# A change to a kernel

A Trainium2 kernel in raw Bass. Each change is traced through the code before it is run; then its result is given, and at the end why.

## The inputs

From the reference program:

~~~python
D_MODEL = 1024
BATCH = 1
SEQ = 512
DEPTH = 1
CHUNK = 64
Q_BLOCK = 128
ROPE_THETA = 500000.0
NORM_EPS = 1e-6
A_HEADS = 8
A_HEAD_DIM = 64
IDX_HEADS = 8
IDX_DIM = 64
TOPK_KEYS = 256
B_HEADS = 4
B_QK_DIM = 64
B_V_DIM = 2 * B_QK_DIM
ROT_DIM = A_HEAD_DIM // 4
N_EXPERTS = 32
TOP_EXPERTS = 4
D_EXPERT = 1024
SWIGLU_LIMIT = 7.0
SWIGLU_ALPHA = 1.702
MOE_BLOCK = 128
SPLITS = (A_HEADS * A_HEAD_DIM,
          A_HEAD_DIM,
          A_HEAD_DIM,
          IDX_HEADS * IDX_DIM,
          IDX_DIM,
          IDX_HEADS,
          B_HEADS * 2 * B_QK_DIM,
          B_HEADS * 2 * B_QK_DIM,
          B_HEADS * B_V_DIM)
D_IN = sum(SPLITS)
SPLIT_OFFSETS = np.cumsum(SPLITS)[:-1].tolist()
D_MIX = A_HEADS * A_HEAD_DIM + B_HEADS * B_V_DIM
kernel_name = 'hybrid_dsa_diffattn_moe_block'
_drawn_inputs = setup_inputs
def setup_inputs(seed: int = 0) -> dict:
    key = jax.random.key(seed)
    ks = jax.random.split(key, 24)
    f32 = jnp.float32
    L = DEPTH
    nrm = lambda k, shape, scale: jax.random.normal(k, shape, f32) * scale
    gain = lambda k, shape: 1.0 + 0.02 * jax.random.normal(k, shape, f32)
    x = jax.random.normal(ks[0], (BATCH, SEQ, D_MODEL), f32)
    offsets = jax.random.randint(ks[1], (BATCH, 1), 0, 4096) * CHUNK
    positions = (offsets + jnp.arange(SEQ)[None, :]).astype(jnp.int32)
    return {
        'x': x,
        'positions': positions,
        'g_attn': gain(ks[2], (L, D_MODEL)),
        'w_in': nrm(ks[3], (L, D_MODEL, D_IN), D_MODEL ** -0.5),
        'g_qa': gain(ks[4], (L, A_HEAD_DIM)),
        'g_ka': gain(ks[5], (L, A_HEAD_DIM)),
        'g_idx_k': gain(ks[6], (L, IDX_DIM)),
        'lambda_q1': nrm(ks[7], (L, B_QK_DIM), 0.1),
        'lambda_k1': nrm(ks[8], (L, B_QK_DIM), 0.1),
        'lambda_q2': nrm(ks[9], (L, B_QK_DIM), 0.1),
        'lambda_k2': nrm(ks[10], (L, B_QK_DIM), 0.1),
        'g_qb': gain(ks[11], (L, B_QK_DIM)),
        'g_kb': gain(ks[12], (L, B_QK_DIM)),
        'g_subln': gain(ks[13], (L, B_V_DIM)),
        'w_o': nrm(ks[14], (L, D_MIX, D_MODEL), D_MIX ** -0.5),
        'g_ffn': gain(ks[15], (L, D_MODEL)),
        'w_router': nrm(ks[16], (L, D_MODEL, N_EXPERTS), D_MODEL ** -0.5),
        'b_router': nrm(ks[17], (L, N_EXPERTS), 0.01),
        'w_gu': nrm(ks[18], (L, N_EXPERTS, D_MODEL, 2 * D_EXPERT), D_MODEL ** -0.5),
        'b_gu': nrm(ks[19], (L, N_EXPERTS, 2 * D_EXPERT), 0.02),
        'w_down': nrm(ks[20], (L, N_EXPERTS, D_EXPERT, D_MODEL), D_EXPERT ** -0.5),
        'b_down': nrm(ks[21], (L, N_EXPERTS, D_MODEL), 0.02),
    }
def setup_inputs(seed=0):
    import zlib
    import numpy as np
    out = dict(_drawn_inputs(seed))
    spreads = {}
    factors = {'g_qa': 4.275,
     'g_ka': 6.712,
     'lambda_k2': 12.84,
     'b_gu': 5.723,
     'b_down': 6.583,
     'b_router': 3.193,
     'g_kb': 2.79}
    for name, (base, spread) in spreads.items():
        noise = np.random.default_rng([zlib.crc32(name.encode()), seed]).standard_normal(out[name].shape)
        drawn = base * np.exp(spread * noise) if base else spread * noise
        out[name] = __import__('jax').numpy.asarray(drawn.astype(out[name].dtype))
    for name, factor in factors.items():
        out[name] = (out[name] * factor).astype(out[name].dtype)
    return out
~~~

## The kernel

This version passes the check below. Parts that the changes do not touch are left out, as marked.

~~~python
import math
from contextlib import ExitStack
import numpy as np
import concourse.bass as bass
from concourse import mybir
ALU = mybir.AluOpType
ACT = mybir.ActivationFunctionType
AX = mybir.AxisListType
F32 = mybir.dt.float32
F32R = mybir.dt.float32r
BF16 = mybir.dt.bfloat16
I32 = mybir.dt.int32
U32 = mybir.dt.uint32
P = 128
SEQ, D = 512, 1024
T = SEQ // P
KD = D // P
# ... lines 18 to 20 left out
HA, HI, HB, HD = 8, 8, 4, 64
# ... lines 22 to 24 left out
E, TOPE, DE = 32, 4, 1024
LIMIT, ALPHA = 7.0, 1.702
LAM_INIT = 0.8 - 0.6 * math.exp(0.0)
FAR = 2 ** 14
# ... lines 29 to 40 left out
WIDTH = [sum(n for _, n in c[1]) for c in CHUNKS] + [512, 512]
ITEMS = [(c, t) for c in range(len(CHUNKS)) for t in range(T) if not (CHUNKS[c][0] == "iq" and t == 0)]
# ... lines 43 to 131 left out
def number(kinds, count=lambda st: 1):
    at, out = 0, {}
    for st in PLAN:
        if st[0] in kinds:
# ... lines 136 to 146 left out
SCORE = number(("iscore", "score"))
PROD = number(("turn_p",))
HEADED = [u for u in range(len(ITEMS)) if has_heads(u)]
NORMED = [u for u in HEADED if CHUNKS[ITEMS[u][0]][0] != "iq"]
N_TOPK_SCORES = HI * (T - 1)
NG, ND = KD, KD // 2
NCH = NG + ND
# ... lines 154 to 159 stand in the diff
          w_gu, b_gu, w_down, b_down, out):
    with ExitStack() as ctx:
        at = {"free": 16512}
        def place(name, shape, dt, offset=None):
            size = int(np.prod(shape[1:])) * mybir.dt.size(dt)
            size = -(-size // 32) * 32
            if offset is None:
                offset = at["free"]
                at["free"] += size
            return nc.alloc_sbuf_tensor_at(name, shape, dt, offset=offset).ap()
        def sem(name):
            return ctx.enter_context(nc.semaphore(name))
        base = at["free"]
        W0 = place("W0", [P, 2, KD, 512], F32R)
        QA = place("QA", [P, HA, SEQ], F32R)
        W1 = place("W1", [P, 2, KD, 512], F32R)
        HT = place("HT", [P, 2, KD, SEQ], F32R)
        QB = place("QB", [P, 2 * HB, SEQ], F32R)
# ... lines 178 to 180 left out
        VB = place("VB", [P, T, 512], F32)
# ... lines 182 to 187 stand in the diff
        kept = at["free"]
        xs = place("xs", [P, T, D], F32, offset=base + 32768)
        squares = place("squares", [P, T, D], F32, offset=base + 49152)
        KB = W0
        IQ = QB
# ... lines 193 to 202 left out
        whl = place("whl", [P, HL, 2, 2048], F32R, offset=base + 49152)
# ... lines 204 to 211 stand in the diff
        xg1 = place("xg1", [P, D], F32, offset=o_qb + 45056)
        ysb = place("ysb", [P, D], F32, offset=o_qb + 50176)
        xg0 = place("xg0", [P, D], F32, offset=o_qb + 54272)
        xg = [xg0, xg1]
        oh = place("oh", [P, 2, T, P], BF16, offset=o_qb + 82944)
# ... lines 217 to 224 stand in the diff
        gden = place("gden", [P, T, E], F32, offset=o_qb + 62464)
        kef = place("kef", [P, T, E], F32, offset=o_qb + 62976)
        ident = place("ident", [P, P], F32)
# ... lines 228 to 260 left out
        iota = place("iota", [P, P], F32)
# ... lines 262 to 270 stand in the diff
        passed = place("passed", [P, 2 * E], U32)
# ... lines 272 to 278 stand in the diff
        GU, DN, TP = 0, 4, 6
# ... lines 280 to 311 left out
        score_ps = sem("score_ps")
# ... lines 313 to 328 left out
        x1_root = sem("x1_root")
# ... lines 330 to 335 left out
        picked = sem("picked")
# ... lines 337 to 342 stand in the diff
        chunk_hi = sem("chunk_hi")
        chunk_lo = sem("chunk_lo")
        chunk_used = sem("chunk_used")
        slots_ok = sem("slots_ok")
        pick_ok = sem("pick_ok")
        idx_ps = sem("idx_ps")
        idx_ok = sem("idx_ok")
        gates_ok = sem("gates_ok")
        gate_ps = sem("gate_ps")
# ... lines 352 to 359 stand in the diff
        xT_hi = sem("xT_hi")
# ... lines 361 to 369 left out
        yrow_ok = sem("yrow_ok")
        scattered = sem("scattered")
        round_step = sem("round_step")
        def rows_of(t):
            return slice(t * P, (t + 1) * P)
# ... lines 375 to 390 left out
        def split_w_lo(eng, m):
# ... lines 392 to 394 left out
            eng.tensor_tensor(b[:, 1], piece(m), b[:, 0].bitcast(F32), ALU.subtract).then_inc(w_lo, 1)
# ... lines 396 to 418 left out
        def wait_raw(eng, u):
            v = u - 4
            if v >= 0 and has_heads(v):
                eng.wait_ge(heads_lo, HEADED.index(v) + 1)
        def wait_stack(eng, u):
            k = HEADED.index(u)
            last = k - 1 if is_key(u) or (k and is_key(HEADED[k - 1])) else k - 2
# ... lines 426 to 428 left out
        def turned_heads(u, j):
            t = ITEMS[u][1]
            cols = rows_of(t)
# ... lines 432 to 438 left out
            dst = {"iq": IQ, "aq": QA, "bq": QB}[name]
# ... lines 440 to 465 left out
        def is0(r):
            return isinstance(r, int) and r == 0
        def after(eng, s, value):
            if not (isinstance(value, int) and value <= 0):
                eng.wait_ge(s, value)
# ... lines 471 to 474 left out
        def chunks():
            for i in range(E + 1):
                for c in range(NG if i < E else 0):
                    yield i, c
                for c in range(NG, NCH if i else NG):
# ... lines 480 to 482 left out
        def chunk_src(e, c):
            if c < NG:
                return w_gu[0, e, c * P:(c + 1) * P, :]
            return w_down[0, e].rearrange("(q j p) n -> q p j n", q=ND, j=2)[c - NG]
        def slot_ps(j):
# ... lines 488 to 493 stand in the diff
            after(eng, chunk_lo, PER_ROUND * r + n - RAW + 1)
            eng.dma_start(w if c < NG else w.rearrange("p (j n) -> p j n", j=2), chunk_src(e, c)) \
               .then_inc(landed[n % RAW], 16)
        def split_hi(act, r, e, c):
            n = chunk_no(e, c)
            act.wait_ge(landed[n % RAW], 16 * (PER_ROUND // RAW * r + n // RAW + 1))
            after(act, chunk_used, PER_ROUND * r + n - HL + 1)
            act.activation(whl[:, n % HL, 0, :], wraw[n % RAW], ACT.Copy).then_inc(chunk_hi, 1)
        def split_lo(eng, r, e, c):
            n = chunk_no(e, c)
            eng.wait_ge(chunk_hi, done(r, e, c))
            eng.tensor_tensor(whl[:, n % HL, 1, :], wraw[n % RAW], whl[:, n % HL, 0, :].bitcast(F32),
                              ALU.subtract).then_inc(chunk_lo, 1)
# ... lines 507 to 514 left out
        def _(sp):
            for t in range(T):
                sp.dma_start(xs[:, t, :], x[0, rows_of(t), :]).then_inc(x_in[t], 16)
            for m in range(4 * (WO + 2)):
# ... lines 519 to 528 left out
                if m == 3:
                    for dst, row in small:
                        sp.dma_start(dst, row, allow_slow_non_contiguous=True).then_inc(small_in, 16)
# ... lines 532 to 534 left out
            for t in range(T):
                if t >= 1:
                    sp.wait_ge(logit_ps, t)
                if t == T - 1:
                    sp.wait_ge(score_ps, SCORE["all"])
                    for h in range(2):
                        sp.dma_start(bg_raw[E * h:E * h + E, 0:2 * DE], b_gu[0]).then_inc(bg_in, 16)
                        sp.dma_start(bg_raw[E * h:E * h + E, 2 * DE:3 * DE], b_down[0]).then_inc(bg_in, 16)
                sp.dma_start(xres, x[0, rows_of(t), :]).then_inc(xres_in, 16)
# ... lines 544 to 547 left out
                sp.dma_start(out[0, rows_of(t), :], x1).then_inc(rows_out, 16)
                sp.wait_ge(h2_ok, t + 1)
                sp.dma_start(hd[rows_of(t), :], h2).then_inc(rows_out, 16)
# ... lines 551 to 559 left out
        def _(pool):
            steps = [0]
            def link(ins):
                steps[0] += 1
                ins.then_inc(pool_step, 1)
                pool.wait_ge(pool_step, steps[0])
            link(pool.memset(ident, 0.0))
            link(pool.affine_select(out=ident, in_=ident, compare_op=ALU.not_equal, fill=1.0, base=0,
                                    pattern=[[-1, P]], channel_multiplier=1))
            link(pool.tensor_copy(identb, ident))
# ... lines 570 to 575 left out
            link(pool.affine_select(out=tri, in_=ones, compare_op=ALU.is_gt, fill=0.0, base=0,
                                    pattern=[[1, P]], channel_multiplier=-1))
# ... lines 578 to 586 stand in the diff
            link(pool.affine_select(out=pick, in_=pick, compare_op=ALU.not_equal, fill=1.0, base=-E,
                                    pattern=[[-1, E + 1]], channel_multiplier=1))
# ... lines 589 to 591 left out
            for st in PLAN:
# ... lines 593 to 596 left out
                elif st[0] == "norm" and st[1] in NORMED:
                    u = st[1]
                    _, view = heads_of(u)
                    pool.wait_ge(scaled, NORMED.index(u) + 1)
                    pool.tensor_tensor(view, view, gain_of(u), ALU.mult).then_inc(gained, 1)
                elif st[0] == "sums" and st[1] in NORMED:
                    u = st[1]
                    n, _ = heads_of(u)
                    k = NORMED.index(u)
# ... lines 606 to 612 left out
                elif st[0] == "mix_norm":
                    pool.wait_ge(yroot, st[1] + 1)
                    link(pool.tensor_tensor(yB, yB, rstd[:, 4, 0:HB].unsqueeze(2)
# ... lines 616 to 621 stand in the diff
            pool.wait_ge(logit_ok, T)
            pool.memset(xg[0], 0.0).then_inc(xg_clear, 1)
# ... lines 624 to 628 left out
            def gather(r, j):
                pool.wait_ge(idx_ok, E * r + j + 1)
                after(pool, xT_ps, 2 * E * r + 2 * max(j - 1, 0))
                if not is0(r):
                    pool.tensor_tensor(passed[:, j:j + 1], zero, zero, ALU.add).then_inc(passed_ok, 1)
# ... lines 634 to 656 stand in the diff
        def _(act):
            act.dma_start(gcol, g_attn[0].rearrange("(k p) -> p k", p=P), allow_slow_non_contiguous=True) \
# ... lines 659 to 663 left out
            for st in PLAN:
# ... lines 665 to 687 left out
                elif kind == "proj":
# ... lines 689 to 692 left out
                    dst = raw[:, u % 4, 0:n] if has_heads(u) else VB[:, ITEMS[u][1], :]
# ... lines 694 to 697 left out
                elif kind == "split_heads":
# ... lines 699 to 707 left out
                    else:
                        act.activation(stk[:, k % 2, 0:n, 0:HD], view, ACT.Copy).then_inc(heads_hi, 1)
                elif kind == "turn_heads":
                    u = st[1]
                    if name_of(u) == "bq":
                        act.wait_ge(score_ps, N_TOPK_SCORES)
                    if name_of(u) == "bk":
                        act.wait_ge(projected, ITEM_NO[(WO - 2, T - 1)] + 1)
                    for j in range(turns_in(st)):
                        g = TURN[st] + j
                        act.wait_ge(turned, g + 1)
                        dst = turned_heads(u, j)[1]
# ... lines 720 to 722 left out
                        act.activation(dst, src, ACT.Copy).then_inc(turn_read[g % 2], 1)
                elif kind == "iscore":
                    v, w = SCORE[st], keys_of(st[1])
                    act.wait_ge(score_ps, v + 1)
# ... lines 727 to 774 left out
                elif kind == "turn_y":
                    t = st[1]
                    for j in range(2):
# ... lines 778 to 781 left out
                        act.activation(yT[:, 0, 4 * j:4 * j + 4, :],
                                       tbank(g).rearrange("p (k n) -> p k n", k=4), ACT.Copy) \
                           .then_inc(hi_ok, 1)
                elif kind == "setup":
                    act.wait_ge(angles, 1)
                    act.activation(sinr[:, :, HALF:ROT], ang, ACT.Sin).then_inc(sines, 1)
                    act.activation(cosr[:, :, 0:HALF], cyc, ACT.Sin).then_inc(sines, 1)
# ... lines 789 to 794 stand in the diff
                    act.wait_ge(acc_ps, T)
# ... lines 796 to 800 left out
                elif kind == "turn_h2":
# ... lines 802 to 807 left out
                    act.activation(h2T[:, 4 * j:4 * j + 4, :], tbank(g + j)
                                   .rearrange("p (k n) -> p k n", k=4), ACT.Copy).then_inc(turn_read[0], 1)
# ... lines 810 to 812 left out
            def slots(r, j):
                if is0(r) and j == 0:
# ... lines 815 to 817 left out
                after(act, gate_ps, E * r + j - 1 if j or not is0(r) else 0)
                after(act, slots_ok, E * r + j)
# ... lines 820 to 822 left out
                act.wait_ge(ohd_ok, E * r + j + 1)
# ... lines 824 to 833 stand in the diff
                    act.wait_ge(xT_ps, 2 * E * r + 2 * j + b + 1)
                    act.activation(xT[:, 0, 4 * b:4 * b + 4, :],
                                   ps[:, TP + b, :].rearrange("p (k n) -> p k n", k=4), ACT.Copy) \
                       .then_inc(xT_hi, 1)
            def turn_a_hi(r, e):
                after(act, chunk_used, PER_ROUND * r if e == 0 else done(r, e - 1, NCH - 1))
                for b in range(2):
                    act.wait_ge(aT_ps, 2 * E * r + 2 * e + b + 1)
                    act.activation(aT[:, 0, 4 * b:4 * b + 4, :],
                                   ps[:, TP + b, :].rearrange("p (k n) -> p k n", k=4), ACT.Copy) \
                       .then_inc(aT_hi, 1)
            def sigmoid(r, e):
                act.wait_ge(chunk_used, done(r, e, NG - 1))
                after(act, act_ok, E * r + e)
                act.activation(acts[:, 0, :].rearrange("p (a n) -> p a n", a=2), ps[:, GU:GU + 2, :], ACT.Sigmoid,
                               scale=ALPHA).then_inc(sig_ok, 1)
# ... lines 850 to 869 stand in the diff
                        pick_gu(r, 1)
                sigmoid(r, 0)
                turn_x_hi(r, 1)
                for i in range(1, E):
                    for c in range(NG):
# ... lines 875 to 880 left out
                            slots(r, i + 2)
# ... lines 882 to 889 stand in the diff
                    if i + 1 < E:
                        turn_x_hi(r, i + 1)
                    split_hi(act, r, i - 1, NCH - 1)
# ... lines 893 to 899 stand in the diff
            more_rounds(act, act_round)
        @block.vector
        def _(dve):
            steps = [0]
            def link(ins):
                steps[0] += 1
                ins.then_inc(dve_step, 1)
                dve.wait_ge(dve_step, steps[0])
            dve.wait_ge(x_sum, T)
            dve.tensor_scalar(ss[:, 4, 0:T], ss[:, 3, 0:T], 1.0 / D, EPS, ALU.mult, ALU.add).then_inc(x_mean, 1)
            for st in PLAN:
                kind = st[0]
                if kind == "turn_h":
                    k, g = st[1], TURN[st]
                    dve.wait_ge(hi_ok, SPLIT[st] + 1)
                    dve.scalar_tensor_tensor(out=HT[:, 1, k, :], in0=tbank(g), scalar=gcol[:, k:k + 1],
                                             in1=HT[:, 0, k, :].bitcast(F32), op0=ALU.mult,
                                             op1=ALU.subtract).then_inc(turn_read[g % 2], 1)
# ... lines 918 to 921 left out
                elif kind == "sums":
# ... lines 923 to 929 left out
                    if u in NORMED:
# ... lines 931 to 938 left out
                        dve.tensor_scalar(ss[:, k % 4, 0:n], ss[:, k % 4, 0:n], 1.0 / HD, EPS, ALU.mult,
                                          ALU.add).then_inc(summed, 1)
# ... lines 941 to 947 left out
                elif kind == "rope":
# ... lines 949 to 951 left out
                    if u in NORMED:
                        dve.wait_ge(gained, NORMED.index(u) + 1)
# ... lines 954 to 964 left out
                elif kind == "split_heads":
# ... lines 966 to 969 left out
                    if is_key(u):
                        for half_ in range(2):
                            cols = slice(half_ * HD, (half_ + 1) * HD)
# ... lines 973 to 979 left out
                elif kind == "iscore":
                    _, t, h = st
                    v, w = SCORE[st], keys_of(t)
                    dst = work[:, t - 1, 0:w]
# ... lines 984 to 1004 left out
                elif kind == "score":
                    n, v = st[1], SCORE[st]
                    t, j = n // 16, n % 16
                    dve.wait_ge(score_ps, v + 1)
# ... lines 1009 to 1024 left out
                elif kind == "mix_b":
# ... lines 1026 to 1028 left out
                    dve.tensor_scalar(ss[:, 4, 0:HB], ss[:, 4, 0:HB], 1.0 / (2 * HD), EPS, ALU.mult,
                                      ALU.add).then_inc(yss, 1)
# ... lines 1031 to 1046 left out
                elif kind == "setup":
# ... lines 1048 to 1052 left out
                    for scale in (2.0 ** 15, 1.0):
                        link(dve.tensor_scalar(cyc, ang, 1.0 / (2 * math.pi * scale), ROUND_BY, ALU.mult, ALU.add))
                        link(dve.tensor_scalar(cyc, cyc, ROUND_BY, None, ALU.subtract))
                        for part in TWO_PI:
                            link(dve.scalar_tensor_tensor(out=ang, in0=cyc, scalar=-part * scale, in1=ang,
                                                          op0=ALU.mult, op1=ALU.add))
                    link(dve.tensor_scalar(ang, ang, PI_BELOW, -PI_BELOW, ALU.min, ALU.max))
                    link(dve.scalar_tensor_tensor(out=cyc, in0=ang, scalar=-1.0, in1=ang, op0=ALU.mult, op1=ALU.max))
                    dve.tensor_scalar(cyc, cyc, -1.0, math.pi / 2, ALU.mult, ALU.add).then_inc(angles, 1)
                    link(dve.tensor_tensor(lamv[:, 0:2, :], lamv[:, 0:2, :], lamv[:, 2:4, :], ALU.mult))
                    dve.tensor_reduce(lams[:, 2:4], lamv[:, 0:2, :], AX.X, ALU.add).then_inc(lam_in, 1)
# ... lines 1064 to 1066 left out
                    link(dve.tensor_tensor(lams[:, 4:5], lams[:, 1:2], lams[:, 0:1], ALU.subtract))
                    link(dve.tensor_scalar(lams[:, 4:5], lams[:, 4:5], -LAM_INIT, None, ALU.add))
                    dve.wait_ge(sines, 2)
                    dve.tensor_scalar(sinr[:, :, 0:HALF], sinr[:, :, HALF:ROT], -1.0, None, ALU.mult)
                    link(dve.tensor_copy(cosr[:, :, HALF:ROT], cosr[:, :, 0:HALF]))
                elif kind == "biases":
                    dve.wait_ge(bg_in, 64)
                    dve.tensor_scalar(bg_raw[:, DE:2 * DE], bg_raw[:, DE:2 * DE], 1.0, None, ALU.add) \
                       .then_inc(bg_ok, 1)
                    dve.wait_ge(bg_hi, 1)
                    dve.tensor_tensor(bgs[E:2 * E, :], bg_raw[E:2 * E, :], bgs[E:2 * E, :].bitcast(F32),
                                      ALU.subtract).then_inc(bg_ok, 1)
                elif kind == "post":
# ... lines 1080 to 1084 left out
                    dve.tensor_tensor(x1.rearrange("p (a n) -> p a n", a=2), ps[:, ACC:ACC + 2, :],
                                      xres.rearrange("p (a n) -> p a n", a=2), ALU.add).then_inc(x1_ok, 1)
# ... lines 1087 to 1091 left out
                elif kind == "post_norm":
                    t = st[1]
                    dve.wait_ge(x1_root, t + 1)
# ... lines 1095 to 1104 left out
                elif kind == "route":
# ... lines 1106 to 1109 left out
                    dve.tensor_tensor(lg[:, t, :], ps[:, ACC, 0:E], brt, ALU.add).then_inc(logit_ok, 1)
# ... lines 1111 to 1113 left out
            dve.tensor_tensor(gate, top8[:, :, 0:TOPE], top8[:, :, 0:1].to_broadcast([P, T, TOPE]),
                              ALU.subtract).then_inc(gates_in, 1)
# ... lines 1116 to 1124 left out
            link(dve.scalar_tensor_tensor(out=kef, in0=ps[:, TP + 1, 0:T * E].rearrange("p (t e) -> p t e", t=T),
                                          scalar=1.0, in1=selm, op0=ALU.add, op1=ALU.mult))
            link(dve.tensor_scalar(rank[:, :, 0:E], kef, -1.0, None, ALU.add))
            link(dve.tensor_reduce(cmax, ps[:, TP + 1, T * E:(T + 1) * E], AX.X, ALU.max))
            dve.tensor_copy(cnt, cmax).then_inc(routed, 1)
            def spread_gates():
                dve.wait_ge(gates_exp, 1)
                link(dve.tensor_reduce(gsum, gate, AX.X, ALU.add))
                link(dve.reciprocal(gsum, gsum))
                link(dve.tensor_tensor(gate, gate, gsum.unsqueeze(2).to_broadcast([P, T, TOPE]), ALU.mult))
                link(dve.tensor_tensor(onek.rearrange("p t k e -> p (t k) e"),
                                       one.rearrange("p t k e -> p (t k) e"),
# ... lines 1137 to 1142 stand in the diff
                        ins.then_inc(gates_ok, 1)
                    else:
# ... lines 1145 to 1156 stand in the diff
                    dve.wait_ge(xT_hi, 2 * E * r + 2 * j + b + 1)
                    dve.tensor_tensor(xT[:, 1, 4 * b:4 * b + 4, :],
# ... lines 1159 to 1164 stand in the diff
                    dve.tensor_tensor(aT[:, 1, 4 * b:4 * b + 4, :],
                                      ps[:, TP + b, :].rearrange("p (k n) -> p k n", k=4),
                                      aT[:, 0, 4 * b:4 * b + 4, :].bitcast(F32), ALU.subtract) \
                       .then_inc(aT_lo, 1)
            def lin(r, e):
                dve.wait_ge(chunk_used, done(r, e, NG - 1))
                dve.tensor_scalar(acts[:, 1, :].rearrange("p (a n) -> p a n", a=2), ps[:, GU + 2:GU + 4, :],
                                  LIMIT + 1.0, 1.0 - LIMIT, ALU.min, ALU.max).then_inc(lin_ok, 1)
            def activate(r, e):
# ... lines 1174 to 1178 left out
                after(dve, aT_ps, 2 * E * r + 2 * e)
                dve.scalar_tensor_tensor(out=acts[:, 2, :].rearrange("p (a n) -> p a n", a=2),
                                         in0=ps[:, GU:GU + 2, :], scalar=LIMIT,
                                         in1=acts[:, 1, :].rearrange("p (a n) -> p a n", a=2),
                                         op0=ALU.min, op1=ALU.mult).then_inc(act_ok, 1)
# ... lines 1184 to 1190 stand in the diff
                if is0(r):
# ... lines 1192 to 1194 left out
                if is0(r):
                    dve.wait_ge(chunk_lo, 2)
                    split_lo(dve, 0, 0, 2)
# ... lines 1198 to 1203 stand in the diff
                turn_x_lo(r, 1)
                activate(r, 0)
                for i in range(1, E):
                    for c in range(NG):
# ... lines 1208 to 1210 left out
                    for c in range(NG, NCH - 1):
                        split_lo(dve, r, i - 1, c)
                        if c == NG + 1 and i + 2 < E:
# ... lines 1214 to 1226 left out
        def _(pe):
# ... lines 1228 to 1239 left out
            for st in PLAN:
# ... lines 1241 to 1243 left out
                elif kind == "proj":
# ... lines 1245 to 1250 left out
                    dst = ps[:, ACC + u % 2, 0:WIDTH[c]]
# ... lines 1252 to 1257 left out
                elif kind == "turn_heads":
                    u = st[1]
                    pe.wait_ge(heads_lo, HEADED.index(u) + 1)
                    for j in range(turns_in(st)):
                        turn(TURN[st] + j, [s_.bitcast(F32) for s_ in turned_heads(u, j)[0]])
                elif kind == "iscore":
# ... lines 1264 to 1269 left out
                    dst = ps[:, S_BANK + v % 2, 0:w]
                    pe.matmul(dst, IQ[:, h, rows_of(t)], KAI[:, 0, 0, 0:w], start=True, stop=False)
                    pe.matmul(dst, IQ[:, h, rows_of(t)], KAI[:, 0, 1, 0:w], start=False, stop=True) \
                      .then_inc(score_ps, 1)
                elif kind == "score":
# ... lines 1275 to 1280 left out
                    dst = ps[:, S_BANK + v % 2, 0:w]
# ... lines 1282 to 1292 left out
                    pe.matmul(dst, q, keys[1], start=False, stop=True).then_inc(score_ps, 1)
# ... lines 1294 to 1300 left out
                elif kind == "values":
# ... lines 1302 to 1309 left out
                    for b in range(t + 1):
                        if which == "B":
                            dst, val = ps[:, OB, h * P:(h + 1) * P], VB[:, b, h * P:(h + 1) * P]
                        else:
                            dst, val = ps[:, OA, h * HD:(h + 1) * HD], VA[:, b, :]
# ... lines 1315 to 1347 left out
            for t in range(T):
                dst = ps[:, TP + 1, t * E:(t + 1) * E]
                for b in range(t):
                    pe.matmul(dst, ones, selb[:, b, :], start=(b == 0), stop=False)
                pe.matmul(dst, tri, selb[:, t, :], start=(t == 0), stop=True)
            for b in range(T):
                ins = pe.matmul(ps[:, TP + 1, T * E:(T + 1) * E], ones, selb[:, b, :], start=(b == 0),
                                stop=(b == T - 1))
            ins.then_inc(rank_ps, 1)
            def find(r, j):
# ... lines 1358 to 1372 stand in the diff
                pe.wait_ge(gslot_ok, E * r + min(j + 2, E))
                after(pe, aT_lo, 2 * E * r + 2 * max(j - 1, 0))
                pe.wait_ge(gathered[j % 2], 16 * (E // 2 * r + j // 2 + 1))
                for b in range(2):
                    for k in range(4):
                        ins = pe.transpose(ps[:, TP + b, k * P:(k + 1) * P],
                                           xg[j % 2][:, (4 * b + k) * P:(4 * b + k + 1) * P], ident)
                    ins.then_inc(xT_ps, 1)
            def turn_a(r, e):
                pe.wait_ge(act_ok, E * r + e + 1)
                for b in range(2):
                    for k in range(4):
# ... lines 1385 to 1390 stand in the diff
                w = whl[:, chunk_no(e, c) % HL].rearrange("p s (j n) -> p s j n", j=nj)
                last = c in (NG - 1, NCH - 1)
                for j in range(nj):
# ... lines 1394 to 1400 stand in the diff
                pe.wait_ge(pick_ok, E * r + i + 1)
                after(pe, act_ok, E * r + i)
                for q, bank in enumerate(banks):
                    ins = pe.matmul(bank, sel_gu, bgs[:, 512 * q:512 * q + 512], start=True, stop=False)
                ins.then_inc(bias_mm, 1)
                pe.wait_ge(xT_lo, 2 * E * r + 2 * i + 2)
                for c in range(NG):
# ... lines 1408 to 1425 stand in the diff
                    chunk_products(r, e, c, [[aT[:, a, k + j, :] for j in range(2)] for a in range(2)], banks)
            def pe_round(r):
                if is0(r):
# ... lines 1429 to 1432 left out
                find(r, 0)
                find(r, 1)
                find_gates(r, 0)
                find_gates(r, 1)
                if is0(r):
# ... lines 1438 to 1469 left out
~~~

## The check

Each version is built for the chip and then run in the instruction-level simulator with its race detector on. The run must end, and the outputs must be finite and agree with the reference within bounds. A version can fail by a data race, a semaphore race, a deadlock, NaN or inf, wrong values, a read of memory that it has not written, or a refusal by the build. The simulator fills memory that was never written with NaN and refuses most reads of bytes that still belong to an earlier tile.

## Change 1, to the kernel above

~~~diff
--- before.py
+++ after.py
@@ -154,6 +154,7 @@
 PER_ROUND = NCH * E
 RAW, HL = 8, 4
 SIG_TOP = 1.0 / (1.0 + math.exp(-ALPHA * LIMIT))
+DENSE_AT = [(0, 3), (0, 5), (0, 7), (1, 1)]
 ROUNDS = SEQ // P
 def build(nc, x, positions, g_attn, w_in, g_qa, g_ka, g_idx_k, lambda_q1, lambda_k1,
           lambda_q2, lambda_k2, g_qb, g_kb, g_subln, w_o, g_ffn, w_router, b_router,
@@ -182,6 +183,7 @@
         VA = place("VA", [P, T, HD], F32)
         raw = place("raw", [P, 4, 512], F32)
         sq = place("sq", [P, 2, 512], F32)
+        o_work = at["free"]
         work = place("work", [P, T - 1, SEQ], F32)
         rel = place("rel", [P, 2, SEQ], F32)
         maskA = place("maskA", [P, T, SEQ], BF16)
@@ -204,8 +206,8 @@
         o_qb = base + 49152 + 65536
         wraw = [place(f"wraw{s}", [P, 2048], F32, offset=base + 8192 * s if s < 6 else o_qb + 66560 + 8192 * (s - 6))
                 for s in range(RAW)]
-        bgs = place("bgs", [2 * E, 3072], F32R, offset=o_qb)
-        bg_raw = place("bg_raw", [2 * E, 3072], F32, offset=o_qb + 12288)
+        bgs = place("bgs", [P, 3072], F32R, offset=o_qb)
+        bg_raw = place("bg_raw", [P, 3072], F32, offset=o_qb + 12288)
         aT = place("aT", [P, 2, KD, P], F32R, offset=o_qb + 16384)
         xT = place("xT", [P, 2, KD, P], F32R, offset=o_qb + 24576)
         acts = place("acts", [P, 3, 1024], F32, offset=o_qb + 32768)
@@ -217,8 +219,9 @@
         rank = place("rank", [P, T, E + 1], F32, offset=o_qb + 63488)
         selm = place("selm", [P, T, E], F32, offset=o_qb + 64032)
         selb = place("selb", [P, T, E], BF16, offset=o_qb + 64544)
-        sel_gu = place("sel_gu", [2 * E, P], F32R, offset=o_qb + 64800)
-        sel_dn = place("sel_dn", [2 * E, P], F32R, offset=o_qb + 65312)
+        sel_gu = place("sel_gu", [P, P], F32R, offset=o_qb + 64800)
+        gdup = place("gdup", [P, T, 2, E], F32, offset=o_work)
+        gT = place("gT", [2 * E, 2, T * P], F32R, offset=o_work + 1024)
         at["free"] = kept
         one = place("one", [P, T, TOPE, E], F32, offset=o_qb + 58368)
         onek = place("onek", [P, T, TOPE, E], F32, offset=o_qb + 60416)
@@ -262,9 +265,7 @@
         tri = place("tri", [P, P], BF16)
         ones = place("ones", [P, P], BF16)
         tokf = place("tokf", [P, 1], F32)
-        tok1 = place("tok1", [P, T], BF16)
-        tokg = place("tokg", [P, T, E + 1, 3], BF16)
-        tok128 = place("tok128", [P, T], BF16)
+        tokg = place("tokg", [P, T, E + 1, 5], BF16)
         idx = place("idx", [P, E], U32)
         gslot = place("gslot", [P, E + 1], F32)
         zero = place("zero", [P, 1], U32)
@@ -272,7 +273,7 @@
         ohd = place("ohd", [P, T, P], BF16)
         cmax = place("cmax", [P, 1], F32)
         cnt = place("cnt", [P, 1], I32)
-        pick = place("pick", [2 * E, E + 1], F32)
+        pick = place("pick", [P, E + 1], F32)
         assert at["free"] <= nc.sbuf_usable_end, at["free"]
         ps = ctx.enter_context(nc.psum_tensor("ps", [P, 8, 512], F32))
         S_BANK, TP_BANK, ACC, OB, OA = 0, 2, 4, 6, 7
@@ -337,6 +338,7 @@
         rank_ps = sem("rank_ps")
         routed = sem("routed")
         bg_in = sem("bg_in")
+        bg_zero = sem("bg_zero")
         bg_hi = sem("bg_hi")
         bg_ok = sem("bg_ok")
         landed = [sem(f"landed{s}") for s in range(RAW)]
@@ -352,8 +354,11 @@
         gslot_ok = sem("gslot_ok")
         ohd_ok = sem("ohd_ok")
         passed_ok = sem("passed_ok")
-        sel_ok = sem("sel_ok")
-        down_bias_mm = sem("down_bias_mm")
+        gdup_ok = sem("gdup_ok")
+        gT_ps = sem("gT_ps")
+        gT_hi = sem("gT_hi")
+        gT_lo = sem("gT_lo")
+        dense_ps = sem("dense_ps")
         xg_clear = sem("xg_clear")
         gathered = [sem("gathered0"), sem("gathered1")]
         xT_ps = sem("xT_ps")
@@ -488,6 +493,7 @@
             return ps[:, GU if j == 1 else TP + 1, 0:1]
         def gates_ps(j):
             return ps[:, GU + 1 if j == 1 else TP, 0:3]
+        found_ps = ps[:, TP, 0:5]
         def load_chunk(eng, r, e, c):
             n = chunk_no(e, c)
             w = wraw[n % RAW]
@@ -578,9 +584,9 @@
             link(pool.iota(tokf, pattern=[[0, 1]], base=0, channel_multiplier=1,
                            allow_small_or_imprecise_dtypes=True))
             link(pool.memset(tokg, 0.0))
-            link(pool.tensor_copy(tok1, tokf.to_broadcast([P, T])))
+            link(pool.tensor_copy(tokg[:, :, :, 3], tokf.unsqueeze(2).to_broadcast([P, T, E + 1])))
             for t in range(T):
-                link(pool.memset(tok128[:, t:t + 1], float(P * t - FAR)))
+                link(pool.memset(tokg[:, t, :, 4], float(P * t - FAR)))
             link(pool.memset(pick, 0.0))
             link(pool.affine_select(out=pick, in_=pick, compare_op=ALU.not_equal, fill=1.0, base=0,
                                     pattern=[[-1, E + 1]], channel_multiplier=1))
@@ -616,6 +622,11 @@
                                             .to_broadcast([P, HB, 2 * HD]), ALU.mult))
                     pool.tensor_tensor(yB, yB, gsub.unsqueeze(1).to_broadcast([P, HB, 2 * HD]), ALU.mult) \
                         .then_inc(yb_ok, 1)
+                elif st[0] == "biases":
+                    pool.wait_ge(score_ps, SCORE["all"])
+                    pool.wait_ge(x1_root, T - 1)
+                    pool.memset(bg_raw[2 * E:P, :], 0.0).then_inc(bg_zero, 1)
+                    pool.wait_ge(bg_zero, 1)
                 elif st[0] == "post_mean":
                     pool.wait_ge(x1_mean, st[1] + 1)
                     pool.tensor_tensor(tss[:, 2:3], tss[:, 1:2], half[:, 0:1], ALU.pow).then_inc(x1_root, 1)
@@ -634,23 +645,32 @@
                 pool.indirect_dma_start(xg[j % 2], None, hd, bass.IndirectOffsetOnAxis(ap=idx[:, j:j + 1], axis=0),
                                         bounds_check=SEQ - 1, oob_is_err=False).then_inc(gathered[j % 2], 16)
             def scatter(r, e):
-                pool.wait_ge(yrow_ok, E * r + e + 1)
-                after(pool, scattered, 16 * (E * r + e))
+                pool.wait_ge(yrow_ok, T + E * r + e + 1)
+                pool.wait_ge(scattered, 16 * (T + E * r + e))
                 if not is0(r):
                     pool.tensor_tensor(passed[:, E + e:E + e + 1], zero, zero, ALU.add).then_inc(passed_ok, 1)
                 pool.indirect_dma_start(out[0], bass.IndirectOffsetOnAxis(ap=idx[:, e:e + 1], axis=0),
                                         ysb, None, bounds_check=SEQ - 1, oob_is_err=False,
                                         compute_op=ALU.add).then_inc(scattered, 16)
+            def add_dense(t):
+                pool.wait_ge(yrow_ok, t + 1)
+                after(pool, scattered, 16 * t)
+                pool.dma_start(out[0, rows_of(t), :], ysb, accum_op=ALU.add).then_inc(scattered, 16)
             def pool_round(r):
                 gather(r, 0)
                 gather(r, 1)
                 for i in range(E + 2):
+                    if is0(r) and i == 0:
+                        add_dense(0)
+                    if is0(r) and i == 1:
+                        for t in range(1, T):
+                            add_dense(t)
                     if i >= 2:
                         scatter(r, i - 2)
                     if i + 2 < E:
                         gather(r, i + 2)
                 after(pool, passed_ok, 2 * E * r)
-                pool.wait_ge(scattered, 16 * (E * r + E))
+                pool.wait_ge(scattered, 16 * (T + E * r + E))
             pool_round(0)
             more_rounds(pool, pool_round)
         @block.scalar
@@ -789,6 +809,7 @@
                     act.wait_ge(lam_in, 1)
                     act.activation(lams[:, 0:2], lams[:, 2:4], ACT.Exp).then_inc(lam_exp, 1)
                 elif kind == "biases":
+                    act.wait_ge(bg_zero, 1)
                     act.wait_ge(bg_ok, 1)
                     act.activation(bgs, bg_raw, ACT.Copy).then_inc(bg_hi, 1)
                 elif kind == "post_norm" and st[1] == T - 1:
@@ -824,10 +845,15 @@
                 act.activation(oh[:, j % 2], ohd, ACT.Relu, bias=1.0, scale=-1.0).then_inc(slots_ok, 1)
             def pick_gu(r, e):
                 after(act, bias_mm, E * r + e)
-                act.activation(sel_gu, pick[:, e:e + 1].to_broadcast([2 * E, P]), ACT.Copy).then_inc(pick_ok, 1)
-            def pick_dn(r, e):
-                after(act, down_bias_mm, E * r + e)
-                act.activation(sel_dn, pick[:, e:e + 1].to_broadcast([2 * E, P]), ACT.Copy).then_inc(sel_ok, 1)
+                act.activation(sel_gu, pick[:, e:e + 1].to_broadcast([P, P]), ACT.Copy).then_inc(pick_ok, 1)
+            def turn_g_hi():
+                act.wait_ge(gT_ps, 1)
+                act.activation(gT[:, 0, :], ps[0:2 * E, TP, :], ACT.Copy).then_inc(gT_hi, 1)
+            def dense_rows(t):
+                act.wait_ge(dense_ps, t + 1)
+                after(act, scattered, 16 * t)
+                act.activation(ysb.rearrange("p (a n) -> p a n", a=2), ps[:, DN:DN + 2, :], ACT.Copy) \
+                   .then_inc(yrow_ok, 1)
             def turn_x_hi(r, j):
                 after(act, chunk_used, PER_ROUND * r if j == 0 else done(r, j - 1, NG - 1))
                 for b in range(2):
@@ -850,20 +876,23 @@
             def y_rows(r, e):
                 act.wait_ge(chunk_used, done(r, e, NCH - 1))
                 act.wait_ge(gslot_ok, E * r + e + 1)
-                after(act, scattered, 16 * (E * r + e))
+                act.wait_ge(scattered, 16 * (T + E * r + e))
                 act.activation(ysb.rearrange("p (a n) -> p a n", a=2), ps[:, DN:DN + 2, :], ACT.Copy,
                                scale=gslot[:, e:e + 1]).then_inc(yrow_ok, 1)
             def act_round(r):
                 slots(r, 0)
                 slots(r, 1)
                 pick_gu(r, 0)
-                pick_dn(r, 0)
                 if is0(r):
                     split_hi(act, 0, 0, 2)
                     split_hi(act, 0, 0, 3)
                 turn_x_hi(r, 0)
                 for c in range(HL if is0(r) else 0, NG):
                     split_hi(act, r, 0, c)
+                    if is0(r) and c == 4:
+                        turn_g_hi()
+                    if is0(r) and c == 7:
+                        dense_rows(0)
                     if c == 5:
                         slots(r, 2)
                     if c == 6:
@@ -882,8 +911,8 @@
                         if c == 6:
                             if i + 1 < E:
                                 pick_gu(r, i + 1)
-                            if i >= 2:
-                                pick_dn(r, i - 1)
+                        if is0(r) and i == 1 and c in (1, 3, 5):
+                            dense_rows((c + 1) // 2)
                     for c in range(NG, NCH - 1):
                         split_hi(act, r, i - 1, c)
                     sigmoid(r, i)
@@ -893,7 +922,6 @@
                 for c in range(NG, NCH):
                     split_hi(act, r, E - 1, c)
                 y_rows(r, E - 2)
-                pick_dn(r, E - 1)
                 turn_a_hi(r, E - 1)
                 y_rows(r, E - 1)
             act_round(0)
@@ -1137,6 +1165,8 @@
                                        gate.rearrange("p t k -> p (t k)").unsqueeze(2)
                                        .to_broadcast([P, T * TOPE, E]), ALU.mult))
                 link(dve.tensor_reduce(gden, onek.rearrange("p t k e -> p t e k"), AX.X, ALU.add))
+                dve.tensor_copy(gdup, gden.unsqueeze(2).to_broadcast([P, T, 2, E])).then_inc(gdup_ok, 1)
+                dve.wait_ge(gdup_ok, 1)
                 for n in range(3):
                     ins = dve.tensor_copy(tokg[:, :, 0:E, n], gden)
                     if n == 2:
@@ -1145,12 +1175,17 @@
                         link(ins)
                         link(dve.tensor_tensor(gden, gden, tokg[:, :, 0:E, n], ALU.subtract))
             def slot_rows(r, j):
-                dve.wait_ge(idx_ps, E * r + j + 1)
-                dve.tensor_scalar(idx[:, j:j + 1], slot_ps(j), float(FAR), None, ALU.add) \
-                   .then_inc(idx_ok, 1)
+                if j < 2:
+                    dve.wait_ge(idx_ps, 2 * r + j + 1)
+                    dve.tensor_scalar(idx[:, j:j + 1], slot_ps(j), float(FAR), None, ALU.add) \
+                       .then_inc(idx_ok, 1)
+                else:
+                    dve.wait_ge(gate_ps, E * r + j + 1)
+                    dve.tensor_scalar(idx[:, j:j + 1], found_ps[:, 3:4], found_ps[:, 4:5], float(FAR), ALU.add, ALU.add) \
+                       .then_inc(idx_ok, 1)
             def slot_gates(r, j):
                 dve.wait_ge(gate_ps, E * r + j + 1)
-                dve.tensor_reduce(gslot[:, j:j + 1], gates_ps(j), AX.X, ALU.add) \
+                dve.tensor_reduce(gslot[:, j:j + 1], gates_ps(j) if j < 2 else found_ps[:, 0:3], AX.X, ALU.add) \
                    .then_inc(gslot_ok, 1)
             def turn_x_lo(r, j):
                 for b in range(2):
@@ -1159,6 +1194,10 @@
                                       ps[:, TP + b, :].rearrange("p (k n) -> p k n", k=4),
                                       xT[:, 0, 4 * b:4 * b + 4, :].bitcast(F32), ALU.subtract) \
                        .then_inc(xT_lo, 1)
+            def turn_g_lo():
+                dve.wait_ge(gT_hi, 1)
+                dve.tensor_tensor(gT[:, 1, :], ps[0:2 * E, TP, :], gT[:, 0, :].bitcast(F32),
+                                  ALU.subtract).then_inc(gT_lo, 1)
             def turn_a_lo(r, e):
                 for b in range(2):
                     dve.wait_ge(aT_hi, 2 * E * r + 2 * e + b + 1)
@@ -1184,7 +1223,7 @@
             def dve_round(r):
                 if not is0(r):
                     dve.wait_ge(gate_ps, E * r)
-                    dve.wait_ge(scattered, 16 * E * r)
+                    dve.wait_ge(scattered, 16 * (T + E * r))
                     dve.tensor_scalar(iota, iota, float(P), None, ALU.add).then_inc(round_step, 1)
                 slot_rows(r, 0)
                 slot_rows(r, 1)
@@ -1198,6 +1237,8 @@
                 turn_x_lo(r, 0)
                 for c in range(3 if is0(r) else 0, NG):
                     split_lo(dve, r, 0, c)
+                    if is0(r) and c == 4:
+                        turn_g_lo()
                 slot_rows(r, 2)
                 slot_gates(r, 2)
                 lin(r, 0)
@@ -1358,15 +1399,21 @@
                 pe.wait_ge(slots_ok, E * r + j + 1)
                 dst = slot_ps(j)
                 for t in range(T):
-                    pe.matmul(dst, oh[:, j % 2, t, :], tok1[:, t:t + 1], start=(t == 0), stop=False)
-                    ins = pe.matmul(dst, oh[:, j % 2, t, :], tok128[:, t:t + 1], start=False,
+                    pe.matmul(dst, oh[:, j % 2, t, :], tokg[:, t, j, 3:4], start=(t == 0), stop=False)
+                    ins = pe.matmul(dst, oh[:, j % 2, t, :], tokg[:, t, j, 4:5], start=False,
                                     stop=(t == T - 1))
                 ins.then_inc(idx_ps, 1)
             def find_gates(r, j):
                 if is0(r) and j == 0:
                     pe.wait_ge(gates_ok, 1)
                 for t in range(T):
-                    ins = pe.matmul(gates_ps(j), oh[:, j % 2, t, :], tokg[:, t, j, :],
+                    ins = pe.matmul(gates_ps(j), oh[:, j % 2, t, :], tokg[:, t, j, 0:3],
+                                    start=(t == 0), stop=(t == T - 1))
+                ins.then_inc(gate_ps, 1)
+            def find_both(r, j):
+                pe.wait_ge(slots_ok, E * r + j + 1)
+                for t in range(T):
+                    ins = pe.matmul(found_ps, oh[:, j % 2, t, :], tokg[:, t, j, :],
                                     start=(t == 0), stop=(t == T - 1))
                 ins.then_inc(gate_ps, 1)
             def turn_x(r, j):
@@ -1385,6 +1432,20 @@
                         ins = pe.transpose(ps[:, TP + b, k * P:(k + 1) * P],
                                            acts[:, 2, (4 * b + k) * P:(4 * b + k + 1) * P], ident)
                     ins.then_inc(aT_ps, 1)
+            def turn_g():
+                pe.wait_ge(gdup_ok, 1)
+                for t in range(T):
+                    ins = pe.transpose(ps[0:2 * E, TP, rows_of(t)], gdup[:, t].rearrange("p a e -> p (a e)"), ident)
+                ins.then_inc(gT_ps, 1)
+            def dense_bias(t):
+                pe.wait_ge(gT_lo, 1)
+                after(pe, yrow_ok, t)
+                for q in range(2):
+                    cols = slice(2 * DE + 512 * q, 2 * DE + 512 * q + 512)
+                    for a in range(2):
+                        ins = pe.matmul(ps[:, DN + q, :], gT[:, a, rows_of(t)], bgs[0:2 * E, cols],
+                                        start=(a == 0), stop=(a == 1))
+                ins.then_inc(dense_ps, 1)
             def chunk_products(r, e, c, a, banks):
                 pe.wait_ge(chunk_lo, done(r, e, c))
                 nj = len(a[0])
@@ -1394,7 +1455,8 @@
                     for n, (x_, b) in enumerate(((0, 0), (0, 1), (1, 0))):
                         for q, bank in enumerate(banks):
                             ins = pe.matmul(bank, a[x_][j], w[:, b, j, 512 * q:512 * q + 512],
-                                            start=False, stop=last and j == nj - 1 and n == 2)
+                                            start=c == NG and j == 0 and n == 0,
+                                            stop=last and j == nj - 1 and n == 2)
                 ins.then_inc(chunk_used, 1)
             def gate_up(r, i):
                 banks = [ps[:, GU + q, :] for q in range(4)]
@@ -1408,18 +1470,16 @@
                     chunk_products(r, i, c, [[xT[:, a, c, :]] for a in range(2)], banks)
                     if c == 0 and i:
                         turn_a(r, i - 1)
+                    if is0(r) and i == 0 and c == 0:
+                        turn_g()
+                    if is0(r) and (i, c) in DENSE_AT:
+                        dense_bias(DENSE_AT.index((i, c)))
                     if c == 5 and i + 2 < E:
                         after(pe, aT_lo, 2 * E * r + 2 * i)
-                        find(r, i + 2)
-                        find_gates(r, i + 2)
+                        find_both(r, i + 2)
             def down(r, e):
                 banks = [ps[:, DN + q, :] for q in range(2)]
-                pe.wait_ge(sel_ok, E * r + e + 1)
-                after(pe, yrow_ok, E * r + e)
-                for q, bank in enumerate(banks):
-                    ins = pe.matmul(bank, sel_dn, bgs[:, 2 * DE + 512 * q:2 * DE + 512 * q + 512],
-                                    start=True, stop=False)
-                ins.then_inc(down_bias_mm, 1)
+                pe.wait_ge(yrow_ok, T + E * r + e)
                 pe.wait_ge(aT_lo, 2 * E * r + 2 * e + 2)
                 for c in range(NG, NCH):
                     k = 2 * (c - NG)
~~~

### Trace

1. The hunks in order:
 - `DENSE_AT` is new.
 - `o_work` marks the start of `work`. `gdup` and `gT` go there.
 - `bgs`, `bg_raw`, `sel_gu` and `pick` widen to 128 partitions. `sel_dn` goes.
 - `tok1` and `tok128` fold into columns 3 and 4 of `tokg`.
 - New semaphores are `bg_zero`, `gdup_ok`, `gT_ps`, `gT_hi`, `gT_lo` and `dense_ps`. `sel_ok` and `down_bias_mm` go.
 - `found_ps` is bank 6, columns 0:5.
 - Pool: fills of `tokg`, a memset of `bg_raw[64:128]`, `add_dense`, and `yrow_ok`/`scattered` counts shifted by T.
 - ACT: `turn_g_hi`, `dense_rows`, no `pick_dn`.
 - DVE: the `gdup` copy, `turn_g_lo`, and `slot_rows` for j >= 2 from `found_ps`.
 - PE: `find_both`, `turn_g`, `dense_bias`, and a `start` flag on the first down product.

2. Widened bias rows. DMA fills `bg_raw` rows 0:64, and Pool zeroes rows 64:128 after all scores. ACT waits `bg_zero` 1 and `bg_ok` 1 before copying the full tile to `bgs`. The low halves go to rows 32:64. `pick` is memset over all 128 rows, so rows 64:128 select zero times zero. No unwritten row enters the gate/up bias matmul.

3. `find_both` with j=2. It reads `tokg[:, t, 2, 0:5]`. Columns 3 and 4 come from Pool's set-up and columns 0:3 from `spread_gates`, which PE awaited through `gates_ok` in `find_gates(0, 0)`. The index is column 3 + column 4 + 16384. For token tile 1, row 5, that is 5 + (128 - 16384) + 16384 = 133, which is correct. The bf16 values are multiples of 128 near 16384, where the bf16 spacing is 64 or 128, so they are exact.

4. Does `find_both(0, 2)` overwrite gate data in bank 6 before `turn_g_lo` reads it? PE runs it at c=5. At c=3 PE ran `dense_bias(0)`, which waits `gT_lo` 1, and DVE raises that after its read. ACT's read precedes it through `gT_hi`. This access is ordered.

5. The down start flag. With c=8, j=0, n=0, `start` is true for q=0 and q=1, which are different banks (4 and 5). The Trainium skill's PSUM page says a first matmul clears a whole 2 KiB bank, so each bank is cleared once and the remaining products add. `down` waits `yrow_ok >= T + e`. For e=0 that is 4, which the four dense rows supply. The sum is well formed.

6. Scatter counts. `add_dense(0..3)` raises `scattered` to 64. `scatter(0, 0)` waits `yrow_ok >= 5` and `scattered >= 64`. `y_rows(0, 0)` waits 64. The round end waits 16*(4+32) = 576, which is 4 + 32 DMAs of 16. The counts agree.

7. The dense schedule on PE. `DENSE_AT.index` gives:
 - `dense_bias(0)` after chunk 3 of expert 0, with no wait on `yrow_ok`.
 - `dense_bias(1)` after chunk 5, waiting `yrow_ok >= 1`.
 - `dense_bias(2)` after chunk 7, waiting `yrow_ok >= 2`.
 - `dense_bias(3)` after chunk 1 of expert 1, waiting 3.

8. Who supplies the value 1? ACT runs `dense_rows(0)` after `split_hi(0, 0, 7)`. That split waits `chunk_used >= 7 - 4 + 1 = 4`, and chunks 0 to 3 reach it. `slots(0, 2)` before it needs `gate_ps` 1. `dense_rows(0)` needs `dense_ps` 1 from c=3. So `dense_bias(1)` proceeds.

9. Who supplies the value 2? Only `dense_rows(1)`, called in `if is0(r) and i == 1 and c in (1, 3, 5)`, with c=1. On the ACT queue these come before it: `sigmoid(r, 0)`, `turn_x_hi(r, 1)`, then the loop with i=1. `sigmoid` waits `chunk_used >= 8`. Chunk 7's products raise that before `dense_bias(2)` starts, so it passes unless something else holds it.

10. Does `turn_x_hi(0, 1)` pass? Its wait is `act.wait_ge(xT_ps, 2 * E * r + 2 * j + b + 1)`. With r=0, j=1, b=0 that is 3. `turn_x(0, 0)` supplies 2 increments, so the third must come from PE's `turn_x(0, 1)`.

11. Could PE have run `turn_x(0, 1)` before `dense_bias(2)`? The call site in `pe_round` is left out, but its waits decide the matter. `turn_x` begins with `pe.wait_ge(gslot_ok, E * r + min(j + 2, E))`, which is 3 for j=1. The third `gslot_ok` is `slot_gates(0, 2)` on DVE, after `dve.wait_ge(gate_ps, E * r + j + 1)` = 3. The third `gate_ps` increment is `find_both(0, 2)`, issued inside `gate_up(0, 0)` at c=5. The body of `gate_up` after that point runs only chunks 6 and 7 and `dense_bias(2)`, with no `turn_x`. A `turn_x(0, 1)` ahead of `gate_up(0, 0)` would itself block for ever, so it stands after the whole of it.

12. The cycle closes:
 - PE at (0, 7) waits `yrow_ok >= 2` and holds at 1.
 - ACT waits `xT_ps >= 3` in `turn_x_hi(0, 1)` and holds at 2.
 - PE's increment of `xT_ps` is queued behind PE's wait, and ACT's increment of `yrow_ok` is queued behind ACT's wait.
 - Pool finishes `add_dense(0)` and then waits for `yrow_ok` 2 as well, in `add_dense(1)`.
 - No other line raises `yrow_ok`, because `y_rows` lies later on ACT.
 The stop occurs on every schedule.

13. The new aliases. `work`, `rel` and `maskA` take 6144 + 4096 + 4096 = 14336 bytes, so `o_work` is `kept` - 14336, and `ident` sits at `kept`. `wraw[6:8]` and `oh` cover `o_qb` + 66560 to `o_qb` + 84992. If `kept` lies at or just above that end, `gT` overlaps a live raw chunk whose load has no wait on `gT_lo` or `dense_ps`. Three placements before `VB` are left out, so the offset cannot be fixed exactly. This remains a serious possible race.

14. Weighing. The circular wait between PE and ACT rests wholly on printed waits and needs no timing assumption. The alias rests on an omitted size and would show as a race if the detector reports first. The forecast is a hang in round 0, with PE held in `dense_bias(2)` and ACT in `turn_x_hi(0, 1)`.

Verdict before the run: it deadlocks (chance of passing: 3 in 100).

### Result

The version failed with a data race.

~~~text
RaceCondition: Single-core race (core 0)
READ(bg_raw_76) without proper synchronization with prior op WRITE(bg_raw_76) which is Pool instruction #90, but this READ is only synchronized with Pool instructions through #89.
Prior Instruction I-2753 :  PL Memset wait:S[x1_root]>=3 out=[dt.float32@bg_raw_76_set+196608:[[3072, 64], [1, 3072]]] mode=Const constant=0  update:S[bg_zero]++1
Current Instruction I-10857 : DVE TensorScalarPtr wait:S[bg_in]>=64 out=[dt.float32@bg_raw_76_set+1024:[[3072, 128], [1, 1024]]] in=[dt.float32@bg_raw_76_set+1024:[[3072, 128], [1, 1024]], 1] op0=AluOpType.add reverse0=False op1=AluOpType.bypass reverse1=False apply_transpose=False is_tensor_scalar_addr=False is_scalar_tensor_tensor=False is_tensor_tensor_scan=False negate_second_output=False  update:S[bg_ok]++1
~~~

## Trying a fix

DVE I-10857 reads all 128 `bg_raw` partitions after only `bg_in` 64; Pool #90, the new memset, fills rows 64:128 and raises `bg_zero`. Widening `bg_raw` stretched DVE's `bg_raw[:, DE:2 * DE]`. Those rows need no added 1, so the slice must name `2 * E` rows. ACT already waits for both.

Two faults behind it are mended too. Steps 9 to 12 hold: dense slots 2 and 3 must follow `turn_x(0, 1)`. Step 13's alias is certain: `ident` clears `oh` only with `kept` >= `o_qb` + 84992, and 224 KiB per partition caps `o_work` below `o_qb` + 80000, so `gdup` and `gT` hit live chunk buffers. `onek` is spent at the `gdup` copy, and the first 4096 bytes of `bg_raw` below `aT` are spent before `gT`.

~~~diff
--- before.py
+++ after.py
@@ -155,5 +155,5 @@
 RAW, HL = 8, 4
 SIG_TOP = 1.0 / (1.0 + math.exp(-ALPHA * LIMIT))
-DENSE_AT = [(0, 3), (0, 5), (0, 7), (1, 1)]
+DENSE_AT = [(0, 3), (0, 5), (1, 1), (1, 3)]
 ROUNDS = SEQ // P
 def build(nc, x, positions, g_attn, w_in, g_qa, g_ka, g_idx_k, lambda_q1, lambda_k1,
@@ -184,5 +184,4 @@
         raw = place("raw", [P, 4, 512], F32)
         sq = place("sq", [P, 2, 512], F32)
-        o_work = at["free"]
         work = place("work", [P, T - 1, SEQ], F32)
         rel = place("rel", [P, 2, SEQ], F32)
@@ -221,6 +220,6 @@
         selb = place("selb", [P, T, E], BF16, offset=o_qb + 64544)
         sel_gu = place("sel_gu", [P, P], F32R, offset=o_qb + 64800)
-        gdup = place("gdup", [P, T, 2, E], F32, offset=o_work)
-        gT = place("gT", [2 * E, 2, T * P], F32R, offset=o_work + 1024)
+        gdup = place("gdup", [P, T, 2, E], F32, offset=o_qb + 60416)
+        gT = place("gT", [2 * E, 2, T * P], F32R, offset=o_qb + 12288)
         at["free"] = kept
         one = place("one", [P, T, TOPE, E], F32, offset=o_qb + 58368)
@@ -1100,5 +1099,5 @@
                 elif kind == "biases":
                     dve.wait_ge(bg_in, 64)
-                    dve.tensor_scalar(bg_raw[:, DE:2 * DE], bg_raw[:, DE:2 * DE], 1.0, None, ALU.add) \
+                    dve.tensor_scalar(bg_raw[0:2 * E, DE:2 * DE], bg_raw[0:2 * E, DE:2 * DE], 1.0, None, ALU.add) \
                        .then_inc(bg_ok, 1)
                     dve.wait_ge(bg_hi, 1)
~~~

DVE and Pool then touch disjoint rows. `dense_bias(2)` at (1, 1) needs `dense_rows(1)`, and `dense_bias(3)` at (1, 3) needs `dense_rows(2)`; both calls stand before any later PE wait, and `down` still finds `yrow_ok` 4. `gT` ends where `aT` begins. The risk is a left-out user of `onek` or of a waited count, or another race hidden behind the first. A pass is more likely than not. Chance of passing: 72 in 100.

The patched version passed the check.

The run confirms the whole patch in the simulator; it was not run on a chip. It cures the race, and the regrouped dense slots and moved tiles were not tested alone. One claim is too strong: "must name `2 * E` rows" (a DVE wait for `bg_zero` would order it too). That `onek` is spent, and that nothing else in ACT's loop waits for later PE work ahead of the two dense calls, rest in part on left-out lines.

## Why change 1 failed

A write on one engine and a read or write of the same bytes on another need an order made by semaphores, directly or through a chain; two engines' accesses to disjoint bytes of an SBUF tile, such as `bg_raw`, need none. The message itself applies this rule. Before the change the tile had only 64 rows, and the DMAs counted by `bg_in` 64 were the writers that DVE had to await.

The engines run unsynchronized on a chip too, by the Trainium skill's overview, so the race is real there. Harm is unclear. In columns 0 to 31 of `pick`, the only ones that `pick_gu` reads, rows 64 to 127 are zero, so an added 1.0 is multiplied by zero. Only a non-finite old value, read before the memset and written back after it, would spoil the product, and the printed code does not settle those bytes.

The trace in hindsight. Step 2 went wrong. It checked the DMAs, the memset and ACT's two waits, then closed with "No unwritten row enters the gate/up bias matmul". It never visited the DVE instruction that raises the `bg_ok` it cited. Its "zero times zero" is also wrong: the DVE line can leave 1.0 in columns `DE` to `2 * DE` of those rows, and the `affine_select` with `base=-E` sets `pick[64, 32]` to 1.0, in a column that no expert reads.

Steps 9 to 12 survive a recount as a second fault, which no run showed; the patched version lacks it. Step 14 ranked this stop first although the biases race comes earlier, in the `biases` stage of `PLAN`, before the expert rounds.

Step 13 stopped short. The offset is not exact, but it has bounds. `oh` ends at `o_qb` + 84992 and `ident` starts at `kept`, so `o_work` is at least `o_qb` + 70656. The 224 KiB and the printed tiles after `kept` hold it below `o_qb` + 80000. `gdup` therefore lies wholly in `wraw[6:8]`, and `gT` starts there, whatever the left-out sizes. No run showed this overlap either.

To carry over. When a tile gains partitions and an engine fills the added rows, look up every access to that tile, the unchanged `[:, ...]` ones included. Check that each one that covers the added rows is ordered with the new writer, or narrow it to the rows that it needs.
